# A change to a kernel

A Trainium2 kernel in Tile. Each change is traced through the code before it is run; then its result is given, and at the end why.

## The inputs

From the reference program:

~~~python
D_MODEL = 1024
BATCH = 1
SEQ = 512
DEPTH = 2
N_A = DEPTH // 2
N_B = DEPTH - N_A
MIX_W = D_MODEL
MEM_W = D_MODEL
IN_W = MIX_W + MEM_W
POOL_WINDOWS = (2, 4, 8, 16)
N_POOL = len(POOL_WINDOWS)
POOL_C = MIX_W // N_POOL
DIFF_HEADS = 4
DIFF_HD = 128
DIFF_VD = 2 * DIFF_HD
Q_BLOCK = 128
SUBLN_EPS = 1e-5
ROPE_THETA = 500000.0
ROT_DIM = DIFF_HD // 4
N_MEM = 256
MEM_HEADS = 4
MEM_HD = MEM_W // MEM_HEADS
D_FF = ((8 * D_MODEL // 3 + 255) // 256) * 256
NORM_EPS = 1e-6
kernel_name = "yoco_pool_diffattn_memory_block"
_drawn_inputs = setup_inputs
def setup_inputs(seed: int = 0) -> dict:
    key = jax.random.key(seed)
    ks = jax.random.split(key, 24)
    f32 = jnp.float32
    def nrm(k, shape, fan_in):
        return jax.random.normal(k, shape, f32) * (fan_in ** -0.5)
    def gain(k, shape):
        return 1.0 + 0.02 * jax.random.normal(k, shape, f32)
    return {
        "x": jax.random.normal(ks[0], (BATCH, SEQ, D_MODEL), f32),
        "mem": jax.random.normal(ks[1], (BATCH, N_MEM, D_MODEL), f32),
        "w_in": nrm(ks[2], (DEPTH, D_MODEL, IN_W), D_MODEL),
        "w_out": nrm(ks[3], (DEPTH, IN_W, D_MODEL), IN_W),
        "g_mix": gain(ks[4], (DEPTH, D_MODEL)),
        "g_ffn": gain(ks[5], (DEPTH, D_MODEL)),
        "w_gate": nrm(ks[6], (DEPTH, D_MODEL, D_FF), D_MODEL),
        "w_up": nrm(ks[7], (DEPTH, D_MODEL, D_FF), D_MODEL),
        "w_down": nrm(ks[8], (DEPTH, D_FF, D_MODEL), D_FF),
        "g_mem": gain(ks[9], (DEPTH, D_MODEL)),
        "w_mem_kv": nrm(ks[10], (DEPTH, D_MODEL, 2 * MEM_W), D_MODEL),
        "pool_w": nrm(ks[11], (N_A, N_POOL, POOL_C, POOL_C), POOL_C),
        "pool_scale": 1.0 + 0.1 * jax.random.normal(ks[12], (N_A, MIX_W), f32),
        "g_kv": gain(ks[13], (D_MODEL,)),
        "w_kv": nrm(ks[14], (D_MODEL, DIFF_HEADS * 2 * DIFF_HD + DIFF_HEADS * DIFF_VD), D_MODEL),
        "lam_q1": 0.1 * jax.random.normal(ks[15], (N_B, DIFF_HD), f32),
        "lam_k1": 0.1 * jax.random.normal(ks[16], (N_B, DIFF_HD), f32),
        "lam_q2": 0.1 * jax.random.normal(ks[17], (N_B, DIFF_HD), f32),
        "lam_k2": 0.1 * jax.random.normal(ks[18], (N_B, DIFF_HD), f32),
        "g_subln": gain(ks[19], (N_B, DIFF_VD)),
        "g_final": gain(ks[20], (D_MODEL,)),
    }
def setup_inputs(seed=0):
    import zlib
    import numpy as np
    out = dict(_drawn_inputs(seed))
    spreads = {}
    factors = {'g_mix': 3.506,
     'g_ffn': 2.816,
     'g_mem': 8.0,
     'g_kv': 4.97,
     'g_subln': 8.0,
     'g_final': 2.945}
    for name, (base, spread) in spreads.items():
        noise = np.random.default_rng([zlib.crc32(name.encode()), seed]).standard_normal(out[name].shape)
        drawn = base * np.exp(spread * noise) if base else spread * noise
        out[name] = __import__('jax').numpy.asarray(drawn.astype(out[name].dtype))
    for name, factor in factors.items():
        out[name] = (out[name] * factor).astype(out[name].dtype)
    return out
~~~

## The kernel

This version passes the check below.

~~~python
import math
from contextlib import ExitStack
import concourse.bass as bass
import concourse.tile as tile
from concourse import mybir
from concourse._compat import with_exitstack
F32 = mybir.dt.float32
F32R = mybir.dt.float32r
BF16 = mybir.dt.bfloat16
I32 = mybir.dt.int32
AF = mybir.ActivationFunctionType
ALU = mybir.AluOpType
AX = mybir.AxisListType
P = 128
D = 1024
S = 512
NM = 256
DFF = 2816
KD = D // P
KF = DFF // P
NT = S // P
HEADS = 4
HD = 128
WINDOWS = (2, 4, 8, 16)
NORM_EPS = 1e-6
SUBLN_EPS = 1e-5
LAMBDA_INIT = 0.8 - 0.6 * math.exp(-0.3 * 1)
G_MIX, G_FFN, G_MEM, G_KV, G_FINAL, G_POOL, G_SUB = 0, 16, 32, 48, 56, 64, 72
N_GAIN = 74
N_ACT = 54
N_TMP = 9
N_WR = 3
N_WH = 3
AHEAD = 2
R_SM = 5.0
R_T = 2.2
R_DP = 5.5
R_DS = 3.2
R_N = 2.7
R_X = 1.0
R_ROPE = 7.5
R_M = 9.0
R_F = 1.6
R_Q = 4.0
R_K = 1.2
R_0 = 3.0
class Pace:
    def __init__(self):
        self.now, self.due = 0.0, {}
    def at(self, event, delay=0.0):
        self.due[event] = self.now + delay
    def when(self, ready):
        return ready if isinstance(ready, float) else self.due.get(ready, math.inf)
    def run(self, tasks):
        tasks = [[t, self.now] for t in tasks]
        while tasks:
            task = next((t for t in tasks if self.when(t[1]) <= self.now), None)
            if task is None:
                self.now = min(self.when(t[1]) for t in tasks)
                assert self.now < math.inf
                continue
            task[1] = self.now
            step = next(task[0], None)
            if step is None:
                tasks.remove(task)
            elif step[0] == "pe":
                self.now += step[1]
                task[1] = self.now
            elif step[0] == "rest":
                task[1] = self.now + step[1]
            elif step[0] == "need":
                task[1] = step[1]
            else:
                tasks.insert(0, [step[1], self.now])
@with_exitstack
def trunk(ctx, tc, xT, memT, w_in, w_out, w_out1, w_gate, w_up, w_down, w_mk, w_mv, pool_w, w_k, w_v,
          gains, lams, c_ident, c_mask, c_rope, c_cnt, out):
    nc = tc.nc
    V, A = nc.vector, nc.scalar
    pace = Pace()
    const = ctx.enter_context(tc.tile_pool(name="const", bufs=1))
    res = ctx.enter_context(tc.tile_pool(name="res", bufs=1))
    act = ctx.enter_context(tc.tile_pool(name="act", bufs=N_ACT))
    big = ctx.enter_context(tc.tile_pool(name="big", bufs=2))
    wr = ctx.enter_context(tc.tile_pool(name="wr", bufs=N_WR))
    wh = ctx.enter_context(tc.tile_pool(name="wh", bufs=N_WH))
    wl = ctx.enter_context(tc.tile_pool(name="wl", bufs=N_WH))
    tmp = ctx.enter_context(tc.tile_pool(name="tmp", bufs=N_TMP))
    sml = ctx.enter_context(tc.tile_pool(name="sml", bufs=8))
    st = ctx.enter_context(tc.tile_pool(name="st", bufs=2))
    ps_mm = ctx.enter_context(tc.tile_pool(name="ps_mm", bufs=4, space=bass.MemoryType.PSUM))
    ps_sc = ctx.enter_context(tc.tile_pool(name="ps_sc", bufs=2, space=bass.MemoryType.PSUM))
    ps_tr = ctx.enter_context(tc.tile_pool(name="ps_tr", bufs=2, space=bass.MemoryType.PSUM))
    def at(name="a"):
        return act.tile([P, S], F32R, tag="a", name=name)
    def bt(name="b"):
        return big.tile([P, 4, S], F32R, tag="b", name=name)
    def tt(name="t"):
        return tmp.tile([P, S], F32, tag="t", name=name)
    def mmps(name="mm"):
        return ps_mm.tile([P, S], F32, tag="mm", name=name)
    def trps(name="tr"):
        return ps_tr.tile([P, S], F32, tag="tr", name=name)
    def small(n, name):
        return sml.tile([P, n], F32, tag=f"s{n}", name=name)
    f = lambda ap: ap.bitcast(F32)
    def mm(ps, l, r, start, stop):
        tc.keep_in_program_order(nc.tensor.matmul(ps, lhsT=l, rhs=r, start=start, stop=stop))
    def tr(out, in_):
        tc.keep_in_program_order(nc.tensor.transpose(out=out, in_=in_, identity=ident))
    def group(ps, terms, first=True, last=True):
        n = len(terms)
        for i, (l, r) in enumerate(terms):
            mm(ps, l, r, first and i == 0, last and i == n - 1)
            if i % 6 == 5 or i == n - 1:
                yield "pe", (i % 6 + 1) * r.shape[-1] / 2370
    def three(whi, wlo, xhi, xlo):
        return [(whi, xhi), (whi, xlo), (wlo, xhi)]
    def split(src, hi, lo, scale=None):
        if scale is None:
            A.copy(out=hi, in_=src)
            V.tensor_tensor(out=lo, in0=src, in1=f(hi), op=ALU.subtract)
        else:
            A.activation(out=hi, in_=src, func=AF.Copy, scale=scale)
            V.scalar_tensor_tensor(out=lo, in0=src, scalar=scale, in1=f(hi), op0=ALU.mult, op1=ALU.subtract)
    plan, loaded, used = [], [], [0]
    def load_w(src, kt, cols, pieces=1):
        raw = wr.tile([P, kt, cols], F32, tag="w", name="raw")
        hi = wh.tile([P, kt, cols], F32R, tag="w", name="whi")
        lo = wl.tile([P, kt, cols], F32R, tag="w", name="wlo")
        n = kt // pieces
        for i in range(pieces):
            s = slice(i * n, (i + 1) * n)
            nc.sync.dma_start(out=raw[:, s, :], in_=src[:, s, :])
            split(raw[:, s, :], hi[:, s, :], lo[:, s, :])
        return hi, lo
    def load_to(n):
        while len(loaded) < min(n, len(plan)):
            loaded.append(load_w(*plan[len(loaded)]))
    def weights():
        used[0] += 1
        load_to(used[0] + AHEAD)
        return loaded[used[0] - 1]
    def unit(loads, go, need=None):
        plan.extend(loads)
        return go, need
    def stream(units):
        for go, need in units:
            if need is not None:
                yield "need", need
            yield from go()
    g_sb = const.tile([P, N_GAIN], F32, name="g_sb")
    nc.scalar.dma_start(out=g_sb, in_=gains)
    def gain(base, k):
        return g_sb[:, base + k:base + k + 1]
    h = [res.tile([P, S], F32, tag=f"h{k}", name=f"h{k}") for k in range(KD)]
    ident = const.tile([P, P], F32, name="ident")
    ident_b = const.tile([P, P], BF16, name="ident_b")
    ones_d = const.tile([P, 2], F32, name="ones_d")
    V.memset(ones_d, 1.0 / D)
    ones_s = const.tile([P, 2], F32, name="ones_s")
    V.memset(ones_s, 1.0 / 256)
    A.copy(out=small(2, "warm"), in_=ones_s)
    class Sums:
        def __init__(self, n=S):
            self.n, self.first, self.acc = n, None, None
        def add(self, t):
            sq = tt("sq")[:, :self.n]
            A.activation(out=sq, in_=t, func=AF.Square)
            if self.first is None:
                self.first = sq
            elif self.acc is None:
                self.acc = tt("acc")[:, :self.n]
                V.tensor_tensor(out=self.acc, in0=self.first, in1=sq, op=ALU.add)
            else:
                V.tensor_tensor(out=self.acc, in0=self.acc, in1=sq, op=ALU.add)
    def columns(acc, n, ones, eps, name, more=None):
        ps = trps("ps_st")
        for i in range(n):
            mm(ps[:, 2 * i:2 * i + 2], acc[:, i * P:(i + 1) * P], ones, True, True)
        v, t = small(n, "var"), small(n, "nt")
        y = sml.tile([P, n], F32, tag=f"r{n}", name=name)
        if more is None:
            V.tensor_scalar_add(v, ps[:, 0:2 * n:2], eps)
        else:
            V.tensor_tensor(out=v, in0=ps[:, 0:2 * n:2], in1=more, op=ALU.add)
        V.tensor_scalar(out=y.bitcast(I32), in0=v.bitcast(I32), scalar1=-0.5, scalar2=float(0x5F3759DF),
                        op0=ALU.mult, op1=ALU.add)
        for _ in range(3):
            V.tensor_tensor(out=t, in0=v, in1=y, op=ALU.mult)
            V.scalar_tensor_tensor(out=t, in0=t, scalar=-0.5, in1=y, op0=ALU.mult, op1=ALU.mult)
            V.scalar_tensor_tensor(out=y, in0=t, scalar=1.5, in1=y, op0=ALU.add, op1=ALU.mult)
        return y
    def rows(cols, n):
        ps = trps("ps_row")
        for i in range(n):
            tr(ps[:, i * P:(i + 1) * P], cols[:, i:i + 1].broadcast_to([P, P]))
        return ps[:, :n * P]
    def norm_rows(sums, n, rest, event, dst, cols=None):
        yield "rest", rest
        y = columns(sums.acc, n, ones_d, NORM_EPS, "rc")
        if cols is not None:
            V.tensor_copy(out=cols, in_=y)
        yield "pe", 0.1
        yield "rest", 4.0
        A.copy(out=dst, in_=rows(y, n))
        pace.at(event, 1.0)
        yield "pe", 0.4
    class Norm:
        def __init__(self, base):
            self.base, self.xs, self.sums = base, ([], []), Sums()
        def __call__(self, k):
            x_split(self.base, k, self.xs)
            self.sums.add(h[k])
    def x_split(base, k, xs):
        a, b = at(f"xh{k}"), at(f"xl{k}")
        split(h[k], a, b, gain(base, k))
        xs[0].append(a)
        xs[1].append(b)
    def tile_of(src, kt=KD, pieces=1):
        return [(src[:, ks:min(ks + KD, kt), :], min(KD, kt - ks), P, pieces) for ks in range(0, kt, KD)]
    def proj(ps, xs, kt=KD):
        for ks in range(0, kt, KD):
            n = min(KD, kt - ks)
            whi, wlo = weights()
            terms = []
            for k in range(n):
                terms += three(whi[:, k, :], wlo[:, k, :], xs[0][ks + k], xs[1][ks + k])
            yield from group(ps, terms, ks == 0, ks + n == kt)
    m_row = const.tile([P, NM], F32, name="m_row")
    m_col = const.tile([P, NM // P], F32, name="m_col")
    mem_x, mem_k, mem_v, mem_q = {}, {}, {}, {}
    mo = {0: [], 1: []}
    def mem_load(j):
        t = tt("memraw")
        nc.sync.dma_start(out=t.rearrange("p (k m) -> p k m", k=2), in_=memT[:, 2 * j:2 * j + 2, :])
        return t
    def mem_split(l, j, raw, ms):
        a, b = at("mh"), at("ml")
        for i in range(2):
            sl = slice(i * NM, (i + 1) * NM)
            split(raw[:, sl], a[:, sl], b[:, sl], gain(G_MEM + 8 * l, 2 * j + i))
            ms[0].append(a[:, sl])
            ms[1].append(b[:, sl])
    def mem_keys(l, n, need=None, pieces=1):
        def go():
            kh, kl = at("mkh"), at("mkl")
            pss = []
            for i in range(2):
                ps = mmps("mk") if l or n else ps_sc.tile([P, S], F32, tag="sc", name="mk")
                yield from proj(ps[:, :NM], mem_x[l])
                pss.append(ps)
            yield "spawn", leave(pss, kh, kl)
        def leave(pss, kh, kl):
            yield "need", "m_row"
            for i, ps in enumerate(pss):
                sl = slice(i * NM, (i + 1) * NM)
                t = tt("mk32")
                V.tensor_tensor(out=t[:, :NM], in0=ps[:, :NM], in1=m_row, op=ALU.mult)
                split(t[:, :NM], kh[:, sl], kl[:, sl])
            mem_k[l, n] = kh, kl
            pace.at(("mk", l, n), 2.5)
        return unit(tile_of(w_mk[l, 2 * n], pieces=pieces) + tile_of(w_mk[l, 2 * n + 1]), go, need)
    def token_major(src, xs, nt, cols, store, event, after):
        def go():
            w = [weights() for _ in range(2)]
            x, out = xs(), []
            for t2 in range(nt // 2):
                ps = mmps("v")
                a, b = at("vh"), at("vl")
                for m in range(2):
                    t = 2 * t2 + m
                    tk = slice(t * P, (t + 1) * P)
                    o = slice(m * 256, (m + 1) * 256)
                    terms = []
                    for k in range(KD):
                        whi, wlo = w[k // 4]
                        terms += three(x[0][k][:, tk], x[1][k][:, tk], whi[:, k % 4, :], wlo[:, k % 4, :])
                    yield from group(ps[:, o], terms)
                out.append((a, b))
                yield "spawn", leave(ps, t2, out)
        def leave(ps, t2, out):
            yield "need", after
            a, b = out[t2]
            for m in range(2):
                t = 2 * t2 + m
                o = slice(m * 256, (m + 1) * 256)
                split(ps[:, o], a[:, o], b[:, o], cols[:, t:t + 1])
            if t2 == nt // 2 - 1:
                store[event[1:]] = out
                pace.at(event, 2.0)
        return unit([(src[c], 4, 256) for c in range(2)], go)
    def mem_values(l, n):
        return token_major(w_mv[l, n], lambda: mem_x[l], 2, m_col, mem_v, ("mv", l, n), "m_row")
    def mem_queries(l, n, xs, need=None):
        def go():
            mem_q[l, n] = []
            for i in range(2):
                ps = mmps("mq")
                yield from proj(ps, xs())
                a, b = at("mqh"), at("mql")
                split(ps, a, b)
                mem_q[l, n].append((a, b))
            pace.at(("mq", l, n), 2.0)
        return unit(tile_of(w_in[l, KD + 2 * n]) + tile_of(w_in[l, KD + 2 * n + 1]), go, need)
    def mem_chain(l, scales):
        for n in range(HEADS):
            yield "need", ("mk", l, n)
            yield "need", ("mq", l, n)
            pos, neg = scales()
            kh, kl = mem_k[l, n]
            q = mem_q[l, n]
            probs = []
            for pair in range(NT // 2):
                ps = ps_sc.tile([P, 2, NM], F32, tag="sc", name="msc")
                for j in range(2):
                    sl = slice((2 * pair + j) * P, (2 * pair + j + 1) * P)
                    terms = []
                    for i in range(2):
                        kk = slice(i * NM, (i + 1) * NM)
                        terms += three(q[i][0][:, sl], q[i][1][:, sl], kh[:, kk], kl[:, kk])
                    yield from group(ps[:, j, :], terms)
                c = slice(2 * pair, 2 * pair + 2)
                mx, sm = small(2, "mx"), small(2, "sm")
                V.tensor_reduce(out=mx, in_=ps, axis=AX.X, op=ALU.max)
                V.tensor_tensor(out=mx, in0=mx, in1=neg[:, c], op=ALU.mult)
                p = tt("mp").rearrange("p (j m) -> p j m", j=2)
                for j in range(2):
                    A.activation(out=p[:, j, :], in_=ps[:, j, :], func=AF.Exp, bias=mx[:, j:j + 1],
                                 scale=pos[:, 2 * pair + j:2 * pair + j + 1], accum_out=sm[:, j:j + 1])
                V.reciprocal(out=sm, in_=sm)
                for j in range(2):
                    V.tensor_scalar_mul(p[:, j, :], p[:, j, :], sm[:, j:j + 1])
                probs.append(p)
            pace.at(("ms", l, n))
            t = bt("mpt")
            for pair, p in enumerate(probs):
                yield "rest", (R_SM, 1.0)[pair]
                ps = trps("mtr").rearrange("p (m j t) -> p m j t", m=2, j=2)
                for m in range(2):
                    for j in range(2):
                        tr(ps[:, m, j, :], p[:, j, m * P:(m + 1) * P])
                yield "pe", 0.5
                sl = slice(pair * NM, (pair + 1) * NM)
                split(ps.rearrange("p m j t -> p m (j t)"), t[:, 0:2, sl], t[:, 2:4, sl])
            yield "rest", R_T
            yield "need", ("mv", l, n)
            (vh, vl), = mem_v[l, n]
            for i in range(2):
                ps = mmps("mo")
                terms = []
                for m in range(2):
                    sl = slice(m * 256 + i * P, m * 256 + (i + 1) * P)
                    terms += three(vh[:, sl], vl[:, sl], t[:, m, :], t[:, 2 + m, :])
                yield from group(ps, terms)
                a, b = at("moh"), at("mol")
                split(ps, a, b)
                mo[l].append((a, b))
            pace.at(("mo", l, n), 2.0)
    def out_half(src, tiles, need=None, after=None):
        def one(j):
            def go():
                t = tiles()
                ps = mmps("wo")
                yield from proj(ps, ([a for a, _ in t], [b for _, b in t]))
                V.tensor_tensor(out=h[j], in0=ps, in1=h[j], op=ALU.add)
                if after is not None:
                    after(j)
            return unit(tile_of(src[j]), go, need)
        return [one(j) for j in range(KD)]
    def out_quarter(src, tiles, need=None, after=None):
        def two(jj):
            def go():
                t = tiles()
                whi, wlo = weights()
                for i in range(2):
                    j = 2 * jj + i
                    ps = mmps("wo")
                    sl = slice(i * P, (i + 1) * P)
                    terms = []
                    for k in range(4):
                        terms += three(whi[:, k, sl], wlo[:, k, sl], *t[k])
                    yield from group(ps, terms)
                    V.tensor_tensor(out=h[j], in0=ps, in1=h[j], op=ALU.add)
                    if after is not None:
                        after(j)
            return unit([(src[jj], 4, 256)], go, need)
        return [two(jj) for jj in range(KD // 2)]
    def ffn_up(l, norm, rb, hid):
        stock = []
        def one(j):
            def go():
                if j == 0:
                    big_h, big_l = bt("hidh"), bt("hidl")
                    for i in range(4):
                        stock.append((big_h[:, i, :], big_l[:, i, :]))
                pg, pu = mmps("gate"), mmps("up")
                yield from proj(pg, norm.xs)
                t1 = tt("t1")
                yield "spawn", gate(pg, t1, ("gate", l, j))
                yield from proj(pu, norm.xs)
                a, b = stock[j] if j < 4 else (at("hh"), at("hl"))
                hid[0].append(a)
                hid[1].append(b)
                yield "spawn", leave(pu, t1, a, b)
            def leave(pu, t1, a, b):
                yield "need", ("gate", l, j)
                t2 = tt("t2")
                V.tensor_tensor(out=t2, in0=pu, in1=rb[l], op=ALU.mult)
                V.tensor_tensor(out=t2, in0=t1, in1=t2, op=ALU.mult)
                split(t2, a, b)
            return unit(tile_of(w_gate[l, j]) + tile_of(w_up[l, j]), go)
        def gate(pg, t1, event):
            yield "need", ("rbf", l)
            V.tensor_tensor(out=t1, in0=pg, in1=rb[l], op=ALU.mult)
            A.activation(out=t1, in_=t1, func=AF.Silu)
            pace.at(event)
        return [one(j) for j in range(KF)]
    def ffn_down(l, hid, after, n_tiles=KD):
        def one(j):
            def go():
                ps = mmps("down")
                yield from proj(ps, hid, KF)
                V.tensor_tensor(out=h[j], in0=ps, in1=h[j], op=ALU.add)
                after(j)
            return unit(tile_of(w_down[l, j], KF), go)
        return [one(j) for j in range(n_tiles)]
    mix0 = {}
    zs = {}
    cnt = const.tile([P, 16], F32, name="cnt")
    def pool_in(g):
        w = WINDOWS[g]
        def go():
            pss = []
            if g == order[0]:
                yield "need", "x"
            for i in range(2):
                ps = mmps("z")
                yield from proj(ps, norm0.xs)
                pss.append(ps)
            yield "spawn", leave(pss)
        def leave(pss):
            yield "need", "rb0"
            zs[g] = []
            for ps in pss:
                u = tt("u")
                V.tensor_tensor(out=u, in0=ps, in1=rb0, op=ALU.mult)
                s, d = u, 1
                while d < w:
                    n = tt("win")
                    V.tensor_tensor(out=n[:, d:], in0=s[:, d:], in1=s[:, :S - d], op=ALU.add)
                    A.copy(out=n[:, :d], in_=s[:, :d])
                    s, d = n, 2 * d
                o = tt("pooled")
                V.scalar_tensor_tensor(out=o[:, w:], in0=s[:, w:], scalar=1.0 / w, in1=u[:, w:],
                                       op0=ALU.mult, op1=ALU.subtract)
                V.tensor_tensor(out=o[:, :w], in0=s[:, :w], in1=cnt[:, :w], op=ALU.mult)
                V.tensor_tensor(out=o[:, :w], in0=o[:, :w], in1=u[:, :w], op=ALU.subtract)
                a, b = at("ph"), at("pl")
                split(o, a, b)
                zs[g].append((a, b))
            pace.at(("z", g), 5.0)
        return unit(tile_of(w_in[0, 2 * g]) + tile_of(w_in[0, 2 * g + 1]), go)
    def pool_out(g):
        def go():
            whi, wlo = weights()
            mix0[g] = []
            for e in range(2):
                ps = mmps("py")
                sl = slice(e * P, (e + 1) * P)
                terms = []
                for c in range(2):
                    terms += three(whi[:, c, sl], wlo[:, c, sl], *zs[g][c])
                yield from group(ps, terms)
                a, b = at("mixh"), at("mixl")
                split(ps, a, b, gain(G_POOL, 2 * g + e))
                mix0[g].append((a, b))
        return unit([(pool_w[g], 2, 2 * P)], go, ("z", g))
    diff_q, diff_k, diff_v = {}, {}, {}
    mix1 = []
    rope = const.tile([64, 2, S], F32, name="rope")
    swap = [(i + 16) % 32 for i in range(32)]
    scale = HD ** -0.5
    def roped(srcs, rb=None):
        ts = []
        for ps in srcs:
            t = tt("r32")
            if rb is None:
                A.copy(out=t, in_=ps)
            else:
                V.tensor_tensor(out=t, in0=ps, in1=rb, op=ALU.mult)
            ts.append(t)
        g, r = tt("rg"), tt("rs")
        A.copy(out=g[:32, :], in_=ts[0][:32, :])
        A.copy(out=g[32:64, :], in_=ts[1][32:64, :])
        V.stream_shuffle(out=r[:64, :], in_=g[:64, :], mask=swap)
        V.tensor_tensor(out=r[:64, :], in0=r[:64, :], in1=rope[:, 1, :], op=ALU.mult)
        V.tensor_tensor(out=g[:64, :], in0=g[:64, :], in1=rope[:, 0, :], op=ALU.mult)
        out = []
        for c, t in enumerate(ts):
            sl = slice(32 * c, 32 * c + 32)
            V.tensor_tensor(out=t[sl, :], in0=g[sl, :], in1=r[sl, :], op=ALU.add)
            a, b = at("rh"), at("rl")
            split(t, a, b)
            out.append((a, b))
        return out
    def diff_qk(src, n, xs, store, event, rb=None, need=None):
        def go():
            pss = []
            for c in range(2):
                ps = mmps("qk")
                yield from proj(ps, xs())
                pss.append(ps)
            store[n] = roped(pss, rb)
            pace.at((event, n), R_ROPE)
        return unit(tile_of(src[2 * n]) + tile_of(src[2 * n + 1]), go, need)
    def diff_values(n):
        return token_major(w_v[n], lambda: xk, NT, rc1, diff_v, ("dv", n), "rb1")
    def diff_scores(n, probs, s0):
        yield "need", ("dk", n)
        yield "need", ("dq", n)
        for i in range(NT):
            w_ = (i + 1) * P
            w = max(w_, 256)
            qs = slice(i * P, (i + 1) * P)
            mx, s1 = small(2, "dmx"), small(1, "s1")
            pr = []
            for c in range(2):
                ps = ps_sc.tile([P, S], F32, tag="sc", name="dsc")
                (qh, ql), (kh, kl) = diff_q[n][c], diff_k[n][c]
                for z, (l_, r_) in enumerate(three(qh[:, qs], ql[:, qs], kh[:, :w], kl[:, :w])):
                    mm(ps[:, :w], l_, r_, z == 0, False)
                mm(ps[:, i * P:w_], ident_b, mask_b, False, True)
                yield "pe", 3 * w / 2370 + 0.06
                V.tensor_reduce(out=mx[:, c:c + 1], in_=ps[:, :w_], axis=AX.X, op=ALU.max)
                V.tensor_tensor(out=mx[:, c:c + 1], in0=mx[:, c:c + 1], in1=neg1[:, 1, i:i + 1], op=ALU.mult)
                p = tt("dp")
                A.activation(out=p[:, :w_], in_=ps[:, :w_], func=AF.Exp, bias=mx[:, c:c + 1],
                             scale=pos1[:, 1, i:i + 1], accum_out=s0[:, i:i + 1] if c == 0 else s1)
                pr.append(p)
            V.reciprocal(out=s1, in_=s1)
            V.scalar_tensor_tensor(out=s1, in0=s1, scalar=neg_lam, in1=s0[:, i:i + 1], op0=ALU.mult, op1=ALU.mult)
            V.scalar_tensor_tensor(out=pr[0][:, :w_], in0=pr[1][:, :w_], scalar=s1, in1=pr[0][:, :w_],
                                   op0=ALU.mult, op1=ALU.add)
            probs.append(pr[0])
            pace.at(("dp", n, i), R_DP)
            if i == 0:
                pace.at(("ds", n))
            yield "rest", R_DS
    def diff_chain():
        for n in range(HEADS):
            s0, probs = small(NT, "s0"), []
            yield "spawn", diff_scores(n, probs, s0)
            yield "need", ("ds", n)
            ah, al = bt("ath"), bt("atl")
            V.memset(f(ah[:, 3, 256:384]), 0.0)
            V.memset(f(al[:, 3, 256:384]), 0.0)
            for i in range(NT):
                yield "need", ("dp", n, i)
                ps = trps("dtr").rearrange("p (j t) -> p j t", j=NT)
                for j in range(i + 1):
                    tr(ps[:, j, :], probs[i][:, j * P:(j + 1) * P])
                yield "pe", 0.11 * (i + 1)
                sl = slice(i * P, (i + 1) * P)
                split(ps[:, :i + 1, :], ah[:, :i + 1, sl], al[:, :i + 1, sl])
            yield "rest", R_T
            yield "need", ("dv", n)
            v = diff_v[n,]
            o32, sq = [], []
            for e in range(2):
                ps = mmps("do")
                for j in range(NT):
                    lo_ = min(j * P, 256)
                    vh, vl = v[j // 2]
                    col = slice((j % 2) * 256 + e * P, (j % 2) * 256 + (e + 1) * P)
                    yield from group(ps[:, lo_:], three(vh[:, col], vl[:, col], ah[:, j, lo_:], al[:, j, lo_:]),
                                     j == 0, j == NT - 1)
                o = tt("o32")
                A.copy(out=o, in_=ps)
                s = tt("osq")
                A.activation(out=s, in_=o, func=AF.Square)
                o32.append(o)
                sq.append(s)
            V.tensor_tensor(out=sq[0], in0=sq[0], in1=sq[1], op=ALU.add)
            yield "spawn", sub_norm(n, o32, sq[0], s0)
    def sub_norm(n, o32, acc, s0):
        yield "rest", 3.0
        e0 = small(NT, "e0")
        V.scalar_tensor_tensor(out=e0, in0=s0, scalar=SUBLN_EPS, in1=s0, op0=ALU.mult, op1=ALU.mult)
        y = columns(acc, NT, ones_s, None, "rco", more=e0)
        yield "pe", 0.1
        yield "rest", R_N
        ro = rows(y, NT)
        yield "pe", 0.4
        for e in range(2):
            V.scalar_tensor_tensor(out=o32[e], in0=o32[e], scalar=g_sub[:, e:e + 1], in1=ro, op0=ALU.mult, op1=ALU.mult)
            a, b = at("dh"), at("dl")
            split(o32[e], a, b)
            mix1.append((a, b))
        pace.at(("mix", n), 3.0)
    norm0, norm1, xk = Norm(G_MIX), Norm(G_MIX + 8), ([], [])
    norm_f = [Norm(G_FFN), Norm(G_FFN + 8)]
    rbf = {}
    hids = [([], []), ([], [])]
    half = [Sums(NM) for _ in range(2)]
    rb0 = st.tile([P, S], F32, tag="rb", name="rb0")
    x0, x1 = lambda: norm0.xs, lambda: norm1.xs
    order = (3, 2, 1, 0)
    first = [mem_keys(0, 0, pieces=2), mem_keys(0, 1), mem_values(0, 0), pool_in(3)]
    for i in range(1, 4):
        first += [pool_in(order[i]), pool_out(order[i - 1])]
    first += [mem_queries(0, 0, x0), pool_out(order[3]), mem_values(0, 1)]
    first += [mem_queries(0, 1, x0, ("ms", 0, 0)), mem_keys(0, 2),
              mem_queries(0, 2, x0, ("ms", 0, 1)), mem_values(0, 2), mem_keys(0, 3),
              mem_queries(0, 3, x0, ("ms", 0, 2)), mem_values(0, 3)]
    first += out_half(w_out[0], lambda: [t for g in range(4) for t in mix0[g]])
    first += out_half(w_out[1], lambda: mo[0], ("mo", 0, 3), norm_f[0])
    feed0 = ffn_up(0, norm_f[0], rbf, hids[0]) + ffn_down(0, hids[0], norm1)
    rc1 = const.tile([P, NT], F32, name="rc1")
    rb1 = st.tile([P, S], F32, tag="rb", name="rb1")
    def resplit():
        yield "need", ("dq", 3)
        for k in range(KD):
            x_split(G_KV, k, xk)
            yield "rest", R_X
        pace.at("xk")
    second = [diff_qk(w_in[1], 0, x1, diff_q, "dq"), mem_queries(1, 0, x1), mem_keys(1, 0), mem_values(1, 0),
              mem_queries(1, 1, x1), mem_keys(1, 1, ("ms", 1, 0)), mem_values(1, 1),
              diff_qk(w_in[1], 1, x1, diff_q, "dq"), mem_keys(1, 2), mem_queries(1, 2, x1, ("ms", 1, 1)),
              mem_queries(1, 3, x1), diff_qk(w_in[1], 2, x1, diff_q, "dq"), diff_qk(w_in[1], 3, x1, diff_q, "dq"),
              mem_keys(1, 3, ("ms", 1, 2)), mem_values(1, 2), mem_values(1, 3),
              diff_qk(w_k, 0, lambda: xk, diff_k, "dk", rb1, "xk"), diff_values(0)]
    second += out_half(w_out[2], lambda: mo[1], ("mo", 1, 3))
    for n in range(1, HEADS):
        second += [diff_qk(w_k, n, lambda: xk, diff_k, "dk", rb1, ("ds", n - 1)), diff_values(n)]
    second += out_quarter(w_out1[0], lambda: mix1[:4], ("mix", 1))
    second += out_quarter(w_out1[1], lambda: mix1[4:], ("mix", 3), norm_f[1])
    def after(j):
        for i in range(2):
            half[i].add(h[j][:, i * NM:(i + 1) * NM])
    def finish(i, y):
        sl = slice(i * NM, (i + 1) * NM)
        rf = rows(y, NM // P)
        for k in range(KD):
            o = tt("out")[:, :NM]
            V.scalar_tensor_tensor(out=o, in0=h[k][:, sl], scalar=gain(G_FINAL, k), in1=rf, op0=ALU.mult, op1=ALU.mult)
            nc.sync.dma_start(out=out[:, k, sl], in_=o)
    def final(i):
        yield "rest", R_F
        y = columns(half[i].acc, NM // P, ones_d, NORM_EPS, "rf")
        yield "pe", 0.1
        yield "rest", R_N
        finish(i, y)
    def last_tile():
        w = [weights() for _ in range(3)]
        terms = []
        for k in range(KF):
            whi, wlo = w[k // KD]
            terms += three(whi[:, k % KD, :], wlo[:, k % KD, :], hids[1][0][k], hids[1][1][k])
        for i in range(2):
            sl = slice(i * NM, (i + 1) * NM)
            ps = mmps("down")
            yield from group(ps[:, :NM], [(l_, r_[:, sl]) for l_, r_ in terms])
            V.tensor_tensor(out=h[KD - 1][:, sl], in0=ps[:, :NM], in1=h[KD - 1][:, sl], op=ALU.add)
            half[i].add(h[KD - 1][:, sl])
            yield "spawn", final(i)
    feed1 = ffn_up(1, norm_f[1], rbf, hids[1]) + ffn_down(1, hids[1], after, KD - 1)
    feed1 += [unit(tile_of(w_down[1, KD - 1], KF), last_tile)]
    raw, ms0 = [], ([], [])
    for j in range(KD // 2):
        raw.append(mem_load(j))
        mem_split(0, j, raw[j], ms0)
        if j == 0:
            load_to(1)
    mem_x[0] = ms0
    load_to(2)
    nc.sync.dma_start(out=ident, in_=c_ident)
    m_sums = Sums(NM)
    mask_b = const.tile([P, P], BF16, name="mask_b")
    neg_lam = const.tile([P, 1], F32, name="neg_lam")
    g_sub = const.tile([P, 2], F32, name="g_sub")
    def x_in():
        for k in range(KD):
            if k in (0, 4):
                load_to(3 + k // 4)
            nc.sync.dma_start(out=h[k], in_=xT[:, k, :])
            x_split(G_MIX, k, norm0.xs)
        pace.at("x")
        load_to(6)
        nc.sync.dma_start(out=cnt, in_=c_cnt)
        for k in range(KD):
            m_sums.add(raw[k // 2][:, (k % 2) * NM:(k % 2 + 1) * NM])
        yield "spawn", norm_rows(m_sums, NM // P, R_M, "m_row", m_row, m_col)
        yield "rest", R_Q
        for k in range(KD):
            norm0.sums.add(h[k])
            yield "rest", R_K
        yield "spawn", norm_rows(norm0.sums, NT, R_0, "rb0", rb0, rc0)
        yield "rest", 20.0
        lam_in = tt("lam_in").rearrange("p (a b) -> p a b", a=4)
        nc.sync.dma_start(out=lam_in, in_=lams.broadcast_to([P, 4, HD]))
        nc.sync.dma_start(out=rope, in_=c_rope)
        mask32 = tt("mask32")
        nc.sync.dma_start(out=mask32[:, :P], in_=c_mask)
        V.tensor_copy(out=ident_b, in_=ident)
        V.tensor_copy(out=mask_b, in_=mask32[:, :P])
        lp = tt("lp")[:, :2 * HD].rearrange("p (a b) -> p a b", a=2)
        V.tensor_tensor(out=lp, in0=lam_in[:, 0:4:2, :], in1=lam_in[:, 1:4:2, :], op=ALU.mult)
        ls = const.tile([P, 2], F32, name="ls")
        V.tensor_reduce(out=ls, in_=lp, axis=AX.X, op=ALU.add)
        A.activation(out=ls, in_=ls, func=AF.Exp)
        V.scalar_tensor_tensor(out=neg_lam, in0=ls[:, 1:2], scalar=-LAMBDA_INIT, in1=ls[:, 0:1], op0=ALU.add, op1=ALU.subtract)
        V.tensor_scalar_mul(g_sub, g_sb[:, G_SUB:G_SUB + 2], 1.0 - LAMBDA_INIT)
    rc0 = const.tile([P, NT], F32, name="rc0")
    pos0, neg0 = const.tile([P, NT], F32, name="pos0"), const.tile([P, NT], F32, name="neg0")
    def scales0():
        V.tensor_scalar_mul(pos0, rc0, 1.0 / 16)
        V.tensor_scalar_mul(neg0, rc0, -1.0 / 16)
        return pos0, neg0
    pace.run([x_in(), mem_chain(0, scales0), stream(first)])
    rbf[0] = st.tile([P, S], F32, tag="rb", name="rbf0")
    pace.run([norm_rows(norm_f[0].sums, NT, 4.0, ("rbf", 0), rbf[0]), stream(feed0)])
    mem_x[1] = [], []
    for j in range(KD // 2):
        mem_split(1, j, mem_load(j), mem_x[1])
    pos1 = const.tile([P, 2, NT], F32, name="pos1")
    neg1 = const.tile([P, 2, NT], F32, name="neg1")
    made = []
    def scales1():
        if not made:
            for i, s in enumerate((1.0 / 16, scale)):
                V.tensor_scalar_mul(pos1[:, i, :], rc1, s)
                V.tensor_scalar_mul(neg1[:, i, :], rc1, -s)
            made.append(1)
        return pos1[:, 0, :], neg1[:, 0, :]
    pace.run([norm_rows(norm1.sums, NT, 4.0, "rb1", rb1, rc1), mem_chain(1, scales1), diff_chain(), resplit(), stream(second)])
    rbf[1] = st.tile([P, S], F32, tag="rb", name="rbf1")
    pace.run([norm_rows(norm_f[1].sums, NT, 4.0, ("rbf", 1), rbf[1]), stream(feed1)])
def _constants():
    import numpy as np
    ident = np.eye(P, dtype=np.float32)
    mask = np.where(np.arange(P)[None, :] <= np.arange(P)[:, None], 0.0, -1e30).astype(np.float32)
    rot = HD // 4
    inv = np.power(np.float32(500000.0), -np.arange(0, rot, 2, dtype=np.float32) / np.float32(rot)).astype(np.float32)
    ang = (np.arange(S, dtype=np.float32)[:, None] * inv[None, :]).astype(np.float32)
    c, s = np.cos(ang).T, np.sin(ang).T
    rope = np.stack([np.concatenate([c, c] * 2), np.concatenate([-s, s] * 2)], axis=1).astype(np.float32)
    cnt = np.broadcast_to((1.0 / np.arange(1, 17)).astype(np.float32), (P, 16))
    return {"c_ident": ident, "c_mask": mask, "c_rope": rope, "c_cnt": cnt}
def _laid_out(i):
    import numpy as np
    a = {k: np.asarray(v) for k, v in i.items()}
    def feature(x):
        return x.T.reshape(-1, P, x.shape[0]).transpose(1, 0, 2)
    def blocks(w, cols=P):
        *lead, k, n = w.shape
        w = w.reshape(*lead, k // P, P, n // cols, cols)
        m = len(lead)
        return w.transpose(*range(m), m + 2, m + 1, m, m + 3)
    def wide(w, kt, cols):
        *lead, k, n = w.shape
        m = len(lead)
        w = w.reshape(*lead, k // (kt * P), kt, P, n // cols, cols)
        return w.transpose(*range(m), m + 3, m, m + 2, m + 1, m + 4)
    def moved(w):
        w = w.reshape(w.shape[0], HEADS, 2, 4, HD // 4)
        return np.concatenate([w[:, :, :1], w[:, :, 1:, [1, 0, 2, 3]]], axis=2).reshape(w.shape[0], -1)
    w_in = np.stack([a["w_in"][0], np.concatenate([moved(a["w_in"][1][:, :D]), a["w_in"][1][:, D:]], axis=1)])
    w_out = a["w_out"].reshape(2, 2, D, D)
    g = np.concatenate(
        [a[n].reshape(-1, P).T for n in ("g_mix", "g_ffn", "g_mem", "g_kv", "g_final", "pool_scale", "g_subln")], axis=1
    )
    return {
        "xT": feature(a["x"][0]),
        "memT": feature(a["mem"][0]),
        "w_in": blocks(w_in),
        "w_out": blocks(np.stack([w_out[0, 0], w_out[0, 1], w_out[1, 1]])),
        "w_out1": wide(w_out[1, 0], 4, 2 * P).swapaxes(0, 1),
        "w_gate": blocks(a["w_gate"]),
        "w_up": blocks(a["w_up"]),
        "w_down": blocks(a["w_down"]),
        "w_mk": blocks(a["w_mem_kv"][:, :, :D]),
        "w_mv": wide(a["w_mem_kv"][:, :, D:], 4, 2 * P),
        "pool_w": a["pool_w"][0].reshape(4, 2, P, 2 * P).transpose(0, 2, 1, 3),
        "w_k": blocks(moved(a["w_kv"][:, :D])),
        "w_v": wide(a["w_kv"][:, D:], 4, 2 * P),
        "gains": g,
        "lams": np.stack([a[n][0] for n in ("lam_q1", "lam_k1", "lam_q2", "lam_k2")])[None],
    }
def kernel(**inputs):
    import numpy as _np
    import concourse.bacc as _bacc
    from concourse.bass_utils import run_bass_kernel_spmd as _run
    nc = _bacc.Bacc("TRN2", target_bir_lowering=False, num_devices=1)
    arrays, args = {}, []
    for name, v in {**_laid_out(inputs), **_constants()}.items():
        v = _np.ascontiguousarray(v)
        arrays[f"in_{name}"] = v
        args.append(nc.dram_tensor(f"in_{name}", v.shape, mybir.dt.from_np(v.dtype), kind="ExternalInput").ap())
    out = nc.dram_tensor("out_0", (P, KD, S), F32, kind="ExternalOutput").ap()
    with tile.TileContext(nc) as tc:
        trunk(tc, *args, out)
    r = _run(nc, [arrays], core_ids=[0])
    got = _np.asarray(r.results[0]["out_0"])
    return _np.ascontiguousarray(got.transpose(2, 1, 0).reshape(1, S, D))
~~~

## The check

Each version is built for the chip and then run in the instruction-level simulator with its race detector on. The run must end, and the outputs must be finite and agree with the reference within bounds. A version can fail by a data race, a semaphore race, a deadlock, NaN or inf, wrong values, a read of memory that it has not written, or a refusal by the build. The simulator fills memory that was never written with NaN and refuses most reads of bytes that still belong to an earlier tile. Tile gives a tile its slot at its first write; tiles of one tag take their slots in the order in which the code first writes them, while other ready work may be reordered; a deadlock over slots is found when the kernel is built.

## Change 1, to the kernel above

~~~diff
--- before.py
+++ after.py
@@ -44,6 +44,7 @@
 R_Q = 4.0
 R_K = 1.2
 R_0 = 3.0
+START = "x0 x1 w3 x2 x3 x4 w4 x5 x6 w5 x7 m0 m1 m2 m3"
 class Pace:
     def __init__(self):
         self.now, self.due = 0.0, {}
@@ -78,6 +79,7 @@
     nc = tc.nc
     V, A = nc.vector, nc.scalar
     pace = Pace()
+    first_loads = [True]
     const = ctx.enter_context(tc.tile_pool(name="const", bufs=1))
     res = ctx.enter_context(tc.tile_pool(name="res", bufs=1))
     act = ctx.enter_context(tc.tile_pool(name="act", bufs=N_ACT))
@@ -116,13 +118,16 @@
                 yield "pe", (i % 6 + 1) * r.shape[-1] / 2370
     def three(whi, wlo, xhi, xlo):
         return [(whi, xhi), (whi, xlo), (wlo, xhi)]
+    def queued(ins):
+        if first_loads[0]:
+            tc.keep_in_program_order(ins)
     def split(src, hi, lo, scale=None):
         if scale is None:
-            A.copy(out=hi, in_=src)
-            V.tensor_tensor(out=lo, in0=src, in1=f(hi), op=ALU.subtract)
+            queued(A.copy(out=hi, in_=src))
+            queued(V.tensor_tensor(out=lo, in0=src, in1=f(hi), op=ALU.subtract))
         else:
-            A.activation(out=hi, in_=src, func=AF.Copy, scale=scale)
-            V.scalar_tensor_tensor(out=lo, in0=src, scalar=scale, in1=f(hi), op0=ALU.mult, op1=ALU.subtract)
+            queued(A.activation(out=hi, in_=src, func=AF.Copy, scale=scale))
+            queued(V.scalar_tensor_tensor(out=lo, in0=src, scalar=scale, in1=f(hi), op0=ALU.mult, op1=ALU.subtract))
     plan, loaded, used = [], [], [0]
     def load_w(src, kt, cols, pieces=1):
         raw = wr.tile([P, kt, cols], F32, tag="w", name="raw")
@@ -166,14 +171,14 @@
             self.n, self.first, self.acc = n, None, None
         def add(self, t):
             sq = tt("sq")[:, :self.n]
-            A.activation(out=sq, in_=t, func=AF.Square)
+            queued(A.activation(out=sq, in_=t, func=AF.Square))
             if self.first is None:
                 self.first = sq
             elif self.acc is None:
                 self.acc = tt("acc")[:, :self.n]
-                V.tensor_tensor(out=self.acc, in0=self.first, in1=sq, op=ALU.add)
+                queued(V.tensor_tensor(out=self.acc, in0=self.first, in1=sq, op=ALU.add))
             else:
-                V.tensor_tensor(out=self.acc, in0=self.acc, in1=sq, op=ALU.add)
+                queued(V.tensor_tensor(out=self.acc, in0=self.acc, in1=sq, op=ALU.add))
     def columns(acc, n, ones, eps, name, more=None):
         ps = trps("ps_st")
         for i in range(n):
@@ -244,20 +249,16 @@
             ms[1].append(b[:, sl])
     def mem_keys(l, n, need=None, pieces=1):
         def go():
-            kh, kl = at("mkh"), at("mkl")
-            pss = []
+            ps = mmps("mk") if l or n else ps_sc.tile([P, S], F32, tag="sc", name="mk")
             for i in range(2):
-                ps = mmps("mk") if l or n else ps_sc.tile([P, S], F32, tag="sc", name="mk")
-                yield from proj(ps[:, :NM], mem_x[l])
-                pss.append(ps)
-            yield "spawn", leave(pss, kh, kl)
-        def leave(pss, kh, kl):
+                yield from proj(ps[:, i * NM:(i + 1) * NM], mem_x[l])
+            yield "spawn", leave(ps, at("mkh"), at("mkl"))
+        def leave(ps, kh, kl):
             yield "need", "m_row"
-            for i, ps in enumerate(pss):
-                sl = slice(i * NM, (i + 1) * NM)
-                t = tt("mk32")
-                V.tensor_tensor(out=t[:, :NM], in0=ps[:, :NM], in1=m_row, op=ALU.mult)
-                split(t[:, :NM], kh[:, sl], kl[:, sl])
+            t = tt("mk32")
+            three_d = lambda ap: ap.rearrange("p (i m) -> p i m", i=2)
+            V.tensor_tensor(out=three_d(t), in0=three_d(ps), in1=m_row.unsqueeze(1).broadcast_to([P, 2, NM]), op=ALU.mult)
+            split(t, kh, kl)
             mem_k[l, n] = kh, kl
             pace.at(("mk", l, n), 2.5)
         return unit(tile_of(w_mk[l, 2 * n], pieces=pieces) + tile_of(w_mk[l, 2 * n + 1]), go, need)
@@ -680,16 +681,21 @@
     neg_lam = const.tile([P, 1], F32, name="neg_lam")
     g_sub = const.tile([P, 2], F32, name="g_sub")
     def x_in():
-        for k in range(KD):
-            if k in (0, 4):
-                load_to(3 + k // 4)
-            nc.sync.dma_start(out=h[k], in_=xT[:, k, :])
-            x_split(G_MIX, k, norm0.xs)
+        for step in START.split():
+            n = int(step[1])
+            if step[0] == "w":
+                load_to(n)
+            elif step[0] == "x":
+                nc.sync.dma_start(out=h[n], in_=xT[:, n, :])
+                x_split(G_MIX, n, norm0.xs)
+            elif step[0] == "s":
+                norm0.sums.add(h[n])
+            else:
+                for k in (2 * n, 2 * n + 1):
+                    m_sums.add(raw[n][:, (k % 2) * NM:(k % 2 + 1) * NM])
+        nc.sync.dma_start(out=cnt, in_=c_cnt)
         pace.at("x")
-        load_to(6)
-        nc.sync.dma_start(out=cnt, in_=c_cnt)
-        for k in range(KD):
-            m_sums.add(raw[k // 2][:, (k % 2) * NM:(k % 2 + 1) * NM])
+        first_loads[0] = False
         yield "spawn", norm_rows(m_sums, NM // P, R_M, "m_row", m_row, m_col)
         yield "rest", R_Q
         for k in range(KD):
~~~

### Trace

1. Inventory, in diff order.
 - `START` is a string of steps. `first_loads` is a Python flag.
 - `queued` hands an instruction to `tc.keep_in_program_order` while the flag holds. It wraps both arms of `split` and the squares and adds of `Sums`, so it touches tags `a`, `w` (pools wh, wl) and `t`.
 - `mem_keys` puts two 256-column products into one bank (tag `sc` for (0,0), else `mm`), and uses one `mk32` tile with a broadcast `m_row`.
 - `x_in` issues x0..x7 with loads up to 3, 4, 5 among them, then m_sums, then the `cnt` DMA. `load_to(6)` is gone.

2. The loop over `START`. x0 to x7 each occur once, so `norm0.xs` is appended in order k = 0..7. m0..m3 cover k = 0,1 up to 6,7, all eight slices of `raw`. No `s` step occurs, and `norm0.sums.add(h[k])` still runs later, once per k. Nothing is counted twice. `w3`, `w4`, `w5` call `load_to(3)`, `(4)`, `(5)`. `plan` is full because all `unit(...)` calls for `first` ran earlier.

3. Is a weight missing now that `load_to(6)` is removed? `weights()` raises `used` and calls `load_to(used[0] + AHEAD)`. The fourth use calls `load_to(6)`, and the sixth use has asked for 8. `loaded[used-1]` always exists.

4. Does `queued` close a slot cycle? wh and wl have 3 slots. Loads 1, 2 and 3 fill them. The `A.copy` into hi of load 4 needs load 1's slot, which is released after the matmuls of `proj` for the first half of `mem_keys(0, 0)`. Those matmuls are written after all of x_in's first stretch, since its first yield is the `spawn`. If kept order held across engines in one chain, load 4 would wait on later matmuls for ever. The printed lines do not define the call's scope. The existing uses are all on the PE; an issue order is a property of an engine's queue, so the per-engine reading is the natural one. It remains a residual risk.

5. Under per-engine order, ACT holds: mem splits with w1 among them, w2, x0, x1, w3, x2, x3, x4, w4, x5, x6, w5, x7, eight squares. The matmuls that free load 1 read w1's hi/lo and `mem_x[0]`, all earlier on ACT and Vector. Load 4 can proceed. Load 5 needs load 2 freed by the second half of `mem_keys(0, 0)`, whose inputs are w2 and the same `mem_x[0]`. Those matmuls need nothing of x5 or later.

6. Could something precede those matmuls on PE and wait on the held ACT or Vector work? The PE order is kept too. The `columns` matmuls of m_sums wait for the accumulator, which now sits on Vector behind w5 and x7. They are emitted after `yield "rest", R_M`, at 9.0. One 24-term product of 256 columns costs 24 * 256 / 2370 = 2.6, so both halves of `mem_keys(0, 0)` are emitted by 5.2. The `columns` matmuls fall during `mem_keys(0, 1)`. Both releases stand ahead of them on PE, so no ring forms.

7. Would load 6 have been a danger? It needs load 3's slot. It is now created by the fourth `weights()`, after `first_loads[0] = False`, so it is outside the kept order. Its readers' predecessor, the first half of `mem_keys(0, 1)`, is emitted by 7.8. No hold arises.

8. Raw weights: wr has 3 slots. The DMA of load 4 waits for both splits of load 1, earlier on ACT and Vector. Load 5 waits for load 2's splits. The DMAs themselves are not kept.

9. Tag `t`, 9 slots. Four `memraw` tiles are live until their m steps. The squares add first, acc and rotating sq tiles: four raws plus first, sq and acc make seven. A later square waits at worst for a Vector add that is earlier in Vector's kept order and whose inputs are already ordered on ACT. First writes keep the code order. Sound.

10. Tag `a`, 54 slots: 8 tiles for mem, 16 for x, making 24 before the keys. `at("mkh"), at("mkl")` move to the spawn, but a slot is given at first write, which was already in `leave`. There is no additional occupancy.

11. Both halves in one bank. `proj(ps[:, 0:256], ...)` opens with start and ends with stop, then `proj(ps[:, 256:512], ...)` starts. The Trainium skill's PSUM page states that a `first_mm` clears bits over the whole 2 KiB bank but not data. Group 0 is complete and receives no further accumulation, so its sums stay. The groups are successive on PE, not interleaved. 512 fp32 values is exactly 2048 bytes. The reader is created in `leave` after both, so the tile dependency covers both halves and Vector does not read while PE writes.

12. The PSUM pools: (0,0) takes one `sc` bank instead of two, and others take one `mm` bank instead of two. Before m_row is due at about 14.1, the `mm` holders are mk(0,1), then v, then z, z: four banks for four slots. Pressure falls, so no new PSUM wait is created.

13. Operands of the new `tensor_tensor`: in0 is PSUM viewed [128, 2, 256], the only PSUM input. in1 is `m_row` as [128, 1, 256] broadcast to [128, 2, 256] with a zero step on a free dimension, and partitions still come from dim 0. out is the SBUF tile viewed [128, 2, 256]. Everything is fp32. Column i*256+m gets ps times m_row[m], the old formula. `unsqueeze` is a name the old code did not call; `rearrange` and `broadcast_to` are. Its existence is not shown, a small risk.

14. Is `m_row` written first? `yield "need", "m_row"` holds `leave` until `pace.at(event, 1.0)`, recorded after `A.copy(out=dst, ...)`. Written before read, under that name.

15. `split(t, kh, kl)` writes all 512 columns. `mem_chain` reads `kh[:, kk]` with kk = i*NM..., the same layout. `cnt` is still loaded before the pool `leave` reads it, since that code is emitted later.

16. Weighing. Numbers are unchanged: same products, same sums, same scale. The riskiest access is the held split of load 4 and load 5 on ACT and Vector. It is closed by the PE order, in which `mem_keys(0, 0)` precedes the `columns` matmuls gated by `yield "rest", rest` with R_M = 9.0. What remains open is the scope of `keep_in_program_order` and the `unsqueeze` name. The forecast is a pass.

Verdict before the run: it passes the check (chance of passing: 85 in 100).

### Result

The version passed the check.

## Why change 1 passed

A near version deadlocked:

~~~text
DeadlockException: Deadlock detected!
Tile whi_239 (needed by I-242, InstTensorCopy from kernel.py::125) is waiting for a slot of tag 'w' of pool 'wh' (bufs=3); all of that tag's slots are held by whi_190, whi_206, whi_222.
Tile raw_537 (needed by I-540, InstDMACopy from kernel.py::138) is waiting for a slot of tag 'w' of pool 'wr' (bufs=3); all of that tag's slots are held by raw_238, raw_403, raw_486.
If the tiles on a line above must be live at the same time, raise bufs= for their tag or give some of them another tag.
  line 802, in kernel: with tile.TileContext(nc) as tc:
~~~

From that version to this one:

~~~diff
--- before.py
+++ after.py
@@ -45,4 +45,5 @@
 R_K = 1.2
 R_0 = 3.0
+START = "x0 x1 w3 x2 x3 x4 w4 x5 x6 w5 x7 m0 m1 m2 m3"
 class Pace:
     def __init__(self):
@@ -681,14 +682,18 @@
     g_sub = const.tile([P, 2], F32, name="g_sub")
     def x_in():
-        for k in range(KD):
-            if k % 2 == 0:
-                load_to(3 + k // 2)
-            nc.sync.dma_start(out=h[k], in_=xT[:, k, :])
-            x_split(G_MIX, k, norm0.xs)
+        for step in START.split():
+            n = int(step[1])
+            if step[0] == "w":
+                load_to(n)
+            elif step[0] == "x":
+                nc.sync.dma_start(out=h[n], in_=xT[:, n, :])
+                x_split(G_MIX, n, norm0.xs)
+            elif step[0] == "s":
+                norm0.sums.add(h[n])
+            else:
+                for k in (2 * n, 2 * n + 1):
+                    m_sums.add(raw[n][:, (k % 2) * NM:(k % 2 + 1) * NM])
+        nc.sync.dma_start(out=cnt, in_=c_cnt)
         pace.at("x")
-        nc.sync.dma_start(out=cnt, in_=c_cnt)
-        load_to(7)
-        for k in range(KD):
-            m_sums.add(raw[k // 2][:, (k % 2) * NM:(k % 2 + 1) * NM])
         first_loads[0] = False
         yield "spawn", norm_rows(m_sums, NM // P, R_M, "m_row", m_row, m_col)
~~~

The riskiest point is a load split held in ACT and Vector order ahead of the `m_sums` squares. In the near version, `load_to(7)` stood before those squares while `first_loads[0]` was still True.

The ids identify the loads. A load takes six ids (raw, whi, wlo, the DMA, two split instructions) and two x tiles take ten, which gives the spacing of 16; the `cnt` DMA before load 7 makes the last gap 17. So whi_190, whi_206 and whi_222 are loads 4, 5 and 6, and whi_239, next to raw_238, is load 7. Load 7's `A.copy` needs load 4's slot, which is freed by the second half of `mem_keys(0, 1)`. By `pace`, those matmuls run from 7.8 to 10.5. `norm_rows` rests R_M = 9.0, so the `columns` matmuls enter the kept PE order between them and wait for `m_sums`, which is held behind load 7's split. The ring closes. raw_238 cannot be released either, so raw_537 waits as a consequence.

Here `START` stops at `w5`. Load 5 needs only load 2's slot, freed by 5.2, ahead of `columns`. Load 6 is made by the fourth `weights()`, after `first_loads[0] = False`. The rule comes from the code (`N_WH = 3`, kept order) and the message.

On a chip. No chip run of this version is shown, and a pass in the simulator leaves that open.

The trace in hindsight. The forecast was right. Steps 5 to 7 decided it: loads 4 and 5 depend on matmuls emitted by 5.2, before `columns` at 9.0. Step 12 is false in its count: "Before m_row is due at about 14.1, the `mm` holders are mk(0,1), then v, then z, z". By `pace`, the row copy is emitted near 13.7, so m_row is due near 14.7, and `mem_values(0, 0)` ends near 16, so no z bank is open by then and the holders are two. Its conclusion of lower pressure stands. Step 4 rested on a guess about the scope of `keep_in_program_order`; the pass rules out one chain across all engines, which would have closed a ring at load 4. The pass also settles that `unsqueeze` exists and that the broadcast operand is accepted.

To carry over. When weight splits are pinned to ACT and Vector order ahead of a reduction that a pinned PE instruction reads, find for the last pinned load which matmuls free its slot, and check that they all precede that PE instruction.
